# A change to a kernel

A Trainium2 kernel in raw Bass. Each change is traced through the code before it is run; then its result is given, and at the end why.

## The inputs

From the reference program:

~~~python
D_MODEL = 1024
BATCH = 1
SEQ = 256
DEPTH = 2
CHUNK = 64
HG_HEADS = 4
HG_DK = 128
HG_W = HG_HEADS * HG_DK
RET_HEADS = 4
RET_DK = 128
RET_DV = 256
RET_QK = RET_HEADS * RET_DK
RET_V = RET_HEADS * RET_DV
ML_HEADS = 4
ML_DK = 128
ML_DV = 256
ML_QK = ML_HEADS * ML_DK
ML_V = ML_HEADS * ML_DV
CONV_W = 4
D_FF = 4 * D_MODEL
EPS = 1e-6
GATE_CAP = 15.0
ROPE_BASE = 10000.0
N_EVEN = (DEPTH + 1) // 2
N_ODD = DEPTH // 2
EVEN_IN = 4 * HG_W + 2 * RET_QK + 2 * RET_V
EVEN_OUT = HG_W + RET_V
ODD_IN = 2 * ML_QK + 2 * ML_V + 2 * ML_HEADS
DEPTH_2 = 1
DN_HEADS = 4
DN_HEAD_DIM = 128
DN_WIDTH = DN_HEADS * DN_HEAD_DIM
DN_CONV = 4
DN_CHUNK = 64
MB_HEADS = 8
MB_HEAD_DIM = 64
MB_WIDTH = MB_HEADS * MB_HEAD_DIM
MB_BLOCK = 256
MB_TOPK = 3
MB_QCHUNK = 32
N_BRANCH = 2
IN_COLS = 4 * DN_WIDTH + 2 * DN_HEADS + 4 * MB_WIDTH + N_BRANCH * D_MODEL
NORM_EPS = 1e-6
_drawn_inputs = setup_inputs
def setup_inputs(seed=0):
    out = dict(first_inputs(seed))
    for name, value in second_inputs(seed + 1).items():
        if name != "x":
            out[name + "_2"] = value
    return out
def setup_inputs(seed=0):
    import zlib
    import numpy as np
    out = dict(_drawn_inputs(seed))
    spreads = {}
    factors = {'hg_lower_bound': 2.918,
     'od_conv_b': 7.428,
     'g_pre_2': 8.0,
     'g_post_2': 8.0,
     'a_log_2': 5.963,
     'dn_norm_g_2': 8.0}
    for name, (base, spread) in spreads.items():
        noise = np.random.default_rng([zlib.crc32(name.encode()), seed]).standard_normal(out[name].shape)
        drawn = base * np.exp(spread * noise) if base else spread * noise
        out[name] = jnp.asarray(drawn.astype(out[name].dtype))
    for name, factor in factors.items():
        out[name] = (out[name] * factor).astype(out[name].dtype)
    return out
~~~

## The kernel

This version passes the check below. Parts that the changes do not touch are left out, as marked.

~~~python
from contextlib import ExitStack
import numpy as np
import concourse.bass as bass
import concourse.mybir as mybir
from concourse.alu_op_type import AluOpType as ALU
F32 = mybir.dt.float32
F32R = mybir.dt.float32r
BF16 = mybir.dt.bfloat16
ACT = mybir.ActivationFunctionType
AX = mybir.AxisListType.X
P = 128
T = 256
TT = T // P
D = 1024
DC = D // P
# ... lines 16 to 19 left out
TILE = 2048
RAW = 5
SPLIT = 4
# ... lines 23 to 68 left out
TILES = plan_tiles()
FIRST = {}
LAST = {}
# ... lines 72 to 74 left out
    LAST[_t[0]] = _n + 1
# ... lines 76 to 105 left out
_LIN = plan_lin()
LIN = {name.lstrip("*"): n for n, name in enumerate(_LIN)}
# ... lines 108 to 115 left out
def constants():
    f = np.float32
    s, t = np.arange(P)[:, None], np.arange(P)[None, :]
    ident = np.eye(P, dtype=f)
# ... lines 120 to 129 left out
    half = dk // 2
    freq = f(10000.0) ** (-np.arange(half, dtype=f) / f(half))
    ang = (np.arange(T, dtype=f)[None, :] * freq[:, None]).astype(f).astype(np.float64)
    cos, sin = np.cos(ang), np.sin(ang)
    even = {"decay": np.concatenate(decay, 1), "cos": np.concatenate([np.tile(cos, (2, 2))], 1),
            "sin": np.concatenate([np.tile(-sin, (1, 2)), np.tile(sin, (1, 2))], 0)}
    return table, {k: v.astype(f) for k, v in even.items()}
def offsets(table):
    at, out = 0, {}
# ... lines 139 to 142 left out
_C, _CE = constants()
C_AT, C_W = offsets(_C)
CE_AT, CE_W = offsets(_CE)
# ... lines 146 to 162 left out
            ydn=11264, s=8192, pt=11264, ymb=7168, mix=4096, sig_gm0=8192, sig_gm1=9216)
ARENA = 17920
E_AT = dict(qs=0, k=1024, b=2048, D=3072, Z0=4096, Z1=5120, scd=6144, sco=7168, vhg=7680, rq=8704, rk=9728,
            ghg=10752, rv=11776, gret=13824, swap_rq=13824, swap_rk=14848, even=15872, y=0, pt=3072, junk=4608)
# ... lines 167 to 173 stand in the diff
    with ExitStack() as ctx:
        def sb(name, shape, dt=F32):
            return ctx.enter_context(nc.sbuf_tensor(name, shape, dt))
        def sem(name):
            return ctx.enter_context(nc.semaphore(name))
        raw_at = -(-nc.sbuf_base // 32) * 32
        raw = sb("raw", [P, RAW, TILE])
        w_lo = nc.alloc_sbuf_tensor_at("w_lo", [P, RAW, TILE], F32R, offset=raw_at)
        w_hi = sb("w_hi", [P, SPLIT, TILE], F32R)
        x = sb("x", [P, TT, D])
        h_both = sb("h_both", [P, 12, 2, T], F32R)
        h_hi, h_lo = h_both[:, :, 0, :], h_both[:, :, 1, :]
# ... lines 186 to 190 left out
        cst = sb("cst", [P, C_W])
        msk = sb("msk", [P, P + 7 * 64], mybir.dt.uint16)
        stat = sb("stat", [P, 160])
        ada_col = sb("ada_col", [P, 16])
        gat = sb("gat", [P, 80])
        arena = sb("arena", [P, ARENA])
        lin = [ctx.enter_context(nc.psum_tensor(f"lin{i}", [P, 1024], F32)) for i in range(2)]
        acc = ctx.enter_context(nc.psum_tensor("acc", [P, 2048], F32))
        wg = h_hi[:, 8, 0:128].rearrange("p (k a m) -> p k a m", k=DC, a=2)
        wg_hi, wg_lo = wg[:, :, 0, :], wg[:, :, 1, :]
        def col(name, i=0, n=1, rows_=P):
            return colbuf[0:rows_, COL[name] + i:COL[name] + i + n]
        def const_of(name, rows_=P):
            return cst[0:rows_, C_AT[name][0]:C_AT[name][1]]
        ident, ones = const_of("ident"), const_of("ones")
# ... lines 206 to 218 left out
        def own_blocks(ap, b, at=None):
            c = 64 * b if at is None else at
# ... lines 221 to 223 left out
        def ev(name, n=1024, off=0):
            return arena[:, E_AT[name] + off:E_AT[name] + off + n]
        def ev_const(name):
            a, b = CE_AT[name]
            return arena[:, E_AT["even"] + a:E_AT["even"] + b]
        loaded = [sem(f"loaded{i}") for i in range(RAW)]
        x_loaded = [sem(f"x_loaded{i}") for i in range(TT)]
        first_loaded = sem("first_loaded")
# ... lines 232 to 237 stand in the diff
        s_small = sem("small_loaded")
        s_const = sem("const_loaded")
        s_even = sem("even_loaded")
        acc_done = sem("acc_done")
        s_row = sem("row_loaded")
        hi_done = sem("hi_done")
# ... lines 244 to 249 left out
        ss_ready = sem("ss_ready")
        ms_ready = sem("ms_ready")
        sd_ready = sem("sd_ready")
        xn_ready = sem("xn_ready")
        ht_hi = sem("ht_hi")
# ... lines 255 to 340 left out
            def after(s, n=1):
                seen[s.name] = seen.get(s.name, 0) + n
                eng.wait_ge(s, seen[s.name])
            return after
        def filled(eng, name):
            if name in SPECIAL:
                eng.wait_ge(lin_special, SPECIAL[name] + 1)
            else:
                eng.wait_ge(tile_used, ORDINAL[LAST[name]])
        def pair(name):
            return lin[LIN[name] % 2]
# ... lines 352 to 355 left out
        def freed(name):
            return lin_free[LIN[name] % 2]
        def read_out(eng, name):
            eng.wait_ge(freed(name), LIN[name] // 2 + 1)
# ... lines 360 to 364 left out
        def stages(*s):
            order = ["even", "mlp0", "odd", "mlp1", "second"]
            return stop is None or order.index(s[0]) <= order.index(stop)
        n_tiles = len(TILES)
        if stop is not None:
            n_tiles = {"even": LAST["ev_out"], "mlp0": LAST["down0_7"], "odd": LAST["od_out"],
                       "mlp1": LAST["down1_7"], "second": len(TILES)}[stop]
        @block.sync
        def _(sp):
            for t in range(TT):
# ... lines 375 to 382 stand in the diff
                    sp.wait_ge(tile_used, ORDINAL[n - RAW] + 1)
                sp.dma_start(raw[:, n % RAW, :], weights[n]).then_inc(loaded[n % RAW], 16)
            updates = {"even": 1, "mlp0": 2, "odd": 3, "mlp1": 4, "second": 5, None: 5}[stop]
            for t in range(TT):
                for c in range(2):
                    if t == 1 and c == 1:
                        continue
                    sp.wait_ge(x_done, 2 * (TT * (updates - 1) + t) + c + 1)
                    sp.dma_start(out[0, t * P:(t + 1) * P, c * 512:(c + 1) * 512], x[:, t, c * 512:(c + 1) * 512]).then_inc(s_out, 16)
            sp.wait_ge(s_out, 16 * 2 * TT)
        @block.gpsimd
        def _(pool):
            pool.wait_ge(loaded[1], 16)
            pool.dma_start(msk[:, :], masks).then_inc(s_even, 16)
            pool.dma_start(arena[:, E_AT["even"]:E_AT["even"] + CE_W], const_even).then_inc(s_even, 16)
            for i in range({"even": 1, "mlp0": 2, "odd": 3, "mlp1": 4}.get(stop, 6)):
# ... lines 399 to 420 left out
                pool.dma_start(rowbuf[:, :], rows[i:i + 1, :].to_broadcast([P, D])).then_inc(s_row, 16)
        @block.tensor
        def _(pe):
# ... lines 424 to 429 left out
            def high_tile(n):
                pe.wait_ge(hi_done, ORDINAL[n] + 1)
                return w_hi[:, ORDINAL[n] % SPLIT, :]
            def low_tile(n):
                pe.wait_ge(tile_split, n + 1)
                return w_lo[:, n % RAW, :]
            def project_feature_major(name, halves=(0, 1), between=None):
                if 0 in halves:
                    open_pair(name)
                for i in halves:
                    n = FIRST[name] + i
                    hi = high_tile(n)
                    for b in range(2):
                        for k in range(DC):
                            w = slice(k * 256 + b * P, k * 256 + (b + 1) * P)
                            o = pair(name)[:, (2 * i + b) * T:(2 * i + b + 1) * T]
                            h = chunk(k)
                            pe.matmul(o, hi[:, w], h[0], start=b == 0 and k == 0, stop=False)
                            pe.matmul(o, hi[:, w], h[1], start=False, stop=False)
                            if between and b == 1 and k == 3:
                                between()
                    lo = low_tile(n)
                    for b in range(2):
                        for k in range(DC):
                            w = slice(k * 256 + b * P, k * 256 + (b + 1) * P)
                            mm = pe.matmul(pair(name)[:, (2 * i + b) * T:(2 * i + b + 1) * T], lo[:, w], chunk(k)[0], start=False,
                                           stop=b == 1 and k == DC - 1)
                    mm.then_inc(tile_used, 1)
            def project_both_parts(name, j):
# ... lines 459 to 461 left out
                hi = high_tile(n)
# ... lines 463 to 473 left out
            def project_token_major(name, halves=(0, 1), token_tiles=(0, 1), between=None):
                if 0 in halves and 0 in token_tiles:
                    open_pair(name)
                for i in halves:
                    n = FIRST[name] + i
                    hi = high_tile(n)
# ... lines 480 to 495 left out
            def row_products(n, j, t, cs, part_of, first, last, column=lambda t, c: t * 1024 + c * 512):
                hi = high_tile(n)
# ... lines 498 to 637 left out
            def column_as_row(out, j):
                return pe.transpose(out, stat[:, j:j + 1].to_broadcast([P, P]), ident)
# ... lines 640 to 703 left out
            warm = arena[:, WARM:WARM + 256].bitcast(BF16)
            pe.wait_ge(warm_ready, 1)
            for t in range(TT):
# ... lines 707 to 739 stand in the diff
                if l == 0:
                    q, k = ev("qs"), ev("k")
                else:
# ... lines 743 to 749 stand in the diff
                        mm = pe.matmul(acc[:, a + h * P:a + (h + 1) * P], k[:, h * T:h * T + P],
                                       q[:, h * T + P:(h + 1) * T], start=True, stop=True)
                elif l == 7:
# ... lines 753 to 755 left out
                else:
                    for i in range(8):
                        for b in range(2):
                            o = acc[64 * b:64 * b + 64, a + 64 * i:a + 64 * (i + 1)]
                            c = i * P + 64 * b
# ... lines 761 to 767 stand in the diff
            level_scores(0)
            project_token_major("hi", (1,))
            level_scores(1)
            project_token_major("hg", (0,))
            level_scores(2)
            project_token_major("hg", (1,))
            level_scores(3)
            project_feature_major("rq", (0,))
            level_scores(4)
            project_feature_major("rq", (1,))
            project_feature_major("rk", (0,))
            level_scores(5)
            project_feature_major("rk", (1,))
            level_scores(6)
            project_token_major("rv0", (0,))
# ... lines 783 to 792 left out
            head_outputs(acc[:, 0:1024], 128, hg_pt, lambda h, s: ev("vhg", P, s * 512 + h * P)).then_inc(o_done, 1)
# ... lines 794 to 811 left out
            head_outputs(acc, 256, causal_pt(E_AT["pt"]), lambda h, s: ev("rv", 256, s * 1024 + h * 256)).then_inc(o_done, 1)
# ... lines 813 to 1125 left out
        def _(act):
            after = counter(act)
            steps = [0]
            split_next = [0]
            def link(ins):
                steps[0] += 1
                ins.then_inc(act_step, 1)
                act.wait_ge(act_step, steps[0])
            def split_until(n):
                for j in range(split_next[0], min(n, n_tiles)):
                    if is_ada(j):
                        continue
                    o = ORDINAL[j]
                    act.wait_ge(loaded[j % RAW], 16 * (j // RAW + 1))
                    if o >= SPLIT:
                        act.wait_ge(tile_used, o - SPLIT + 1)
                    act.copy(w_hi[:, o % SPLIT, :], raw[:, j % RAW, :]).then_inc(hi_done, 1)
                split_next[0] = max(split_next[0], min(n, n_tiles))
            def ahead(name):
                split_until(past(name, 3))
            def root():
                after(ms_ready)
                s = root.width
                act.activation(stat[:, 32:32 + s], stat[:, 16:16 + s], ACT.Sqrt).then_inc(sd_ready, 1)
# ... lines 1150 to 1153 left out
            def tile_root(t):
                after(ms_ready)
                act.activation(stat[:, 32 + t:33 + t], stat[:, 16 + t:17 + t], ACT.Sqrt, scale=1.0 / D).then_inc(sd_ready, 1)
            def squares(src, t, c):
                at = 4096 + t * D + c * 512
                act.activation(arena[:, at:at + 512], src, ACT.Square, accum_out=stat[:, 2 * t + c:2 * t + c + 1]).then_inc(ss_ready, 1)
# ... lines 1160 to 1168 left out
            def boundary(name, names, gain, bias=None):
# ... lines 1170 to 1176 left out
                def x_root(t):
                    after(ms_ready)
                    act.activation(stat[:, 34 + t:35 + t], stat[:, 18 + t:19 + t], ACT.Sqrt, scale=1.0 / D).then_inc(sd_ready, 1)
                def h_part(t, b):
# ... lines 1181 to 1188 left out
                    ins.then_inc(ht_hi if bias is None or b == 0 else freed(names[t]), 1)
# ... lines 1190 to 1222 left out
            def lead_out(name, t, func, scaled=True):
# ... lines 1224 to 1230 left out
                act.activation(arena[:, z:z + 512], acc[:, t * 512:(t + 1) * 512], func,
                               scale=r_of(t) if scaled else 1.0).then_inc(z_out, 1)
            def gate_rows_out():
                after(gates_done)
                act.copy(arena[0:16, CROSS:CROSS + 512], acc[0:16, 1536:2048]).then_inc(gate_rows, 1)
            def all_partitions_out():
                after(rb_done)
                act.copy(arena[:, LEAD["r"]:LEAD["r"] + T], acc[:, 1024:1024 + T]).then_inc(r_ready, 1)
            def r_of(t):
                return stat[:, 10 + t:11 + t]
            def to_h(names, gain, bias=None, dst=h_hi, first=0):
                for i, name in enumerate(names):
                    filled(act, name)
                    for c in range(4):
                        k = first + 4 * i + c
                        ins = act.activation(dst[:, k, :], pair(name)[:, c * T:(c + 1) * T], ACT.Identity,
                                             scale=gain(k), bias=0.0 if bias is None else bias(k))
                        if c % 2 == 1:
                            ins.then_inc(ht_hi, 1)
            def head_squares(width, junk):
# ... lines 1251 to 1253 left out
                ins.then_inc(ss_ready, 1)
                root.width = TT * H
                root()
            def mlp(l):
# ... lines 1258 to 1262 left out
                for i in range(8):
# ... lines 1264 to 1267 left out
                    if i == 0:
                        after(turned_back)
                        act.copy(r, acc[:, 0:1024]).then_inc(relu_ready, 1)
                    else:
                        for j in range(2):
                            act.wait_ge(tile_used, ORDINAL[FIRST[name] + j] + 1)
                            act.copy(cross(j), part_of_pair(f"{name}.{j}", 1)).then_inc(cross_read, 1)
# ... lines 1275 to 1278 left out
                    if i < 7:
                        split_until(past(f"up{l}_{i}", 4))
            act.dma_start(cst[:, 0:P], const[:, 0:P]).then_inc(s_ident, 16)
# ... lines 1282 to 1317 stand in the diff
            def swap_halves(name):
                filled(act, name)
                to = ev(f"swap_{name}")
                act.copy(to[0:64, :], pair(name)[64:128, :])
                act.copy(to[64:128, :], pair(name)[0:64, :]).then_inc(swap_ready, 1)
            def copy_out(name, dst, func=ACT.Copy, splits=True):
                if splits:
                    ahead(name)
                filled(act, name)
                act.activation(dst.rearrange("p (t c) -> p t c", t=TT) if len(dst.shape) == 2 else dst,
# ... lines 1328 to 1343 stand in the diff
            level_exp()
            split_until(14)
            swap_halves("rq")
            level_exp()
            split_until(15)
# ... lines 1349 to 1371 stand in the diff
            boundary("ev_out", ("n0c0", "n0c1"), lambda k: col("n0m", k))
            mlp(0)
            gate_weights("wg1")
            boundary("down0_7", ("n1a0", "n1a1"), lambda k: col("n1g", k))
            def row(i, base=O_AT["rows"]):
                return arena[0:H, base + i * T:base + (i + 1) * T]
            def conv_silu(dst, bias=None):
                after(conv_ready)
                silu(dst, bias)
            def silu(dst, bias=None):
                for b in range(4):
                    d = arena[:, dst + b * T:dst + (b + 1) * T]
                    ins = act.activation(d, d, ACT.Silu, bias=0.0 if bias is None else col(bias[0], bias[1] + b))
# ... lines 1385 to 1396 stand in the diff
            gate_rows_out()
            ahead("mq")
            all_partitions_out()
            after(z_gate)
            act.activation(gate("z", 16), gate("z", 16), ACT.Tanh, scale=1 / 15.0).then_inc(tanh_done, 1)
            copy_out("mq", arena[:, O_AT["pre"]:O_AT["pre"] + 1024])
            after(abs_ready)
            act.activation(gate("e"), gate("mag"), ACT.Exp, scale=-1.0).then_inc(exp_ready, 1)
# ... lines 1405 to 1407 left out
            ahead("mk")
            split_until(LAST["mk"] + 4)
            split_until(LAST["mv0"] + 3)
            scaled_out("mv0", odd_half("v", 0))
# ... lines 1412 to 1418 left out
            act.activation(w, w, ACT.Exp, scale=-1.0).then_inc(w_exp_ready, 1)
# ... lines 1420 to 1438 left out
            def root_lengths():
                after(ms_ready)
                act.activation(stat[:, 32:40], stat[:, 16:24], ACT.Sqrt).then_inc(sd_ready, 1)
# ... lines 1442 to 1456 left out
            act.activation(gate("e"), gate("mag"), ACT.Exp, scale=-1.0).then_inc(exp_ready, 1)
# ... lines 1458 to 1467 left out
            act.copy(at("qg", 512), acc[:, 512:1024]).then_inc(deg_read, 1)
# ... lines 1469 to 1481 left out
            act.copy(at("beta"), pair("dbeta")[:, :]).then_inc(freed("dbeta"), 1)
# ... lines 1483 to 1500 left out
            ins.then_inc(freed("dvt"), 1)
            evac = {4: "bv", 6: "bz"}
            for l in range(2, 8):
# ... lines 1504 to 1510 left out
                if l < 7:
                    act.copy(at("Pm", 512), acc[:, 0:512]).then_inc(p_copied, 1)
                else:
                    act.copy(low("Pm", 1), acc[64:P, 0:512]).then_inc(p_copied, 1)
# ... lines 1515 to 1517 left out
                if l == 5:
                    act.copy(whole_ones, ones)
                    act.copy(gate_part(f_hi), ada_acc[:, :, :].rearrange("p i c -> p (i c)")).then_inc(gate_cast, 1)
            copy_out("gd0", at("sig_gd0"), ACT.Sigmoid)
            after(u_done)
            act.activation(at("wt", 512), acc[:, 512:1024], ACT.Copy, scale=-1.0).then_inc(wt_ready, 1)
            after(s_done)
            act.copy(at("S", 512), acc[:, 1024:1536]).then_inc(wt_ready, 1)
# ... lines 1526 to 1555 left out
        def _(dve):
            after = counter(dve)
            steps = [0]
            split_next = [0]
            def link(ins):
                steps[0] += 1
                ins.then_inc(dve_step, 1)
                dve.wait_ge(dve_step, steps[0])
            def split_until(n):
                for j in range(split_next[0], min(n, n_tiles)):
                    r = raw[:, j % RAW, :]
                    if is_ada(j):
                        i, part = int(TILES[j][0][3:]), TILES[j][4] // 512
                        dve.wait_ge(loaded[j % RAW], 16 * (j // RAW + 1))
                        if i >= 2 and part == 0:
                            dve.wait_ge(lin_special, SPECIAL[f"ada{i - 2}"] + 1)
                        a = ada_acc[:, i % 2, :]
                        for k in range(4):
                            w = r[:, k * 512:(k + 1) * 512]
                            ck = stat[:, 48 + 4 * part + k:49 + 4 * part + k]
                            if part == 0 and k == 0:
                                link(dve.tensor_scalar(a, w, ck, None, ALU.mult))
                            elif k < 3:
                                link(dve.scalar_tensor_tensor(a, w, ck, a, ALU.mult, ALU.add))
                            else:
                                dve.scalar_tensor_tensor(a, w, ck, a, ALU.mult, ALU.add).then_inc(tile_split, 1)
                                dve.wait_ge(tile_split, j + 1)
                        continue
                    o = ORDINAL[j]
                    dve.wait_ge(hi_done, o + 1)
                    hi = w_hi[:, o % SPLIT, :]
                    dve.tensor_tensor(w_lo[:, j % RAW, :], r, hi.bitcast(F32), ALU.subtract).then_inc(tile_split, 1)
                split_next[0] = max(split_next[0], min(n, n_tiles))
            def ahead(name):
                split_until(past(name, 3))
# ... lines 1591 to 1595 left out
            def after_squares(t):
                after(ss_ready)
                dve.tensor_scalar(stat[:, 16 + t:17 + t], stat[:, 2 * t:2 * t + 1], stat[:, 2 * t + 1:2 * t + 2], EPS * D,
                                  ALU.add, ALU.add).then_inc(ms_ready, 1)
# ... lines 1600 to 1602 left out
            def tile_root(t, meanwhile=lambda: None):
                after_squares(t)
                meanwhile()
                root_of(t)
            def to_h(names, gain, bias=None, dst=(h_hi, h_lo), first=0):
                for i, name in enumerate(names):
                    for c in range(4):
# ... lines 1610 to 1613 left out
                        hi = dst[0][:, k, :].bitcast(F32)
# ... lines 1615 to 1621 left out
                    ins.then_inc(freed(name), 1)
# ... lines 1623 to 1638 left out
            def boundary(name, names, gain, bias=None):
# ... lines 1640 to 1644 left out
                def x_scale(t):
                    after(sd_ready)
                    r = stat[:, 10 + t:11 + t]
                    dve.reciprocal(r, stat[:, 34 + t:35 + t]).then_inc(r_done, 1)
                    after(r_done)
                    if bias is not None:
                        at = LEAD["xs"] + t * D
                        dve.tensor_scalar(arena[:, at:at + D], x[:, t, :], r, None, ALU.mult).then_inc(xn_ready, 1)
                def h_part(t, b):
# ... lines 1654 to 1657 left out
                    ks = range(4 * b, 4 * b + 4)
# ... lines 1659 to 1662 left out
                    if bias is None:
                        for k in ks:
                            ins = dve.scalar_tensor_tensor(of(h_lo, k), src(k), gain(k), of(h_hi, k).bitcast(F32), ALU.mult, ALU.subtract)
                        ins.then_inc(ht_ready if b == 0 else freed(names[t]), 1)
# ... lines 1667 to 1669 left out
                    hi, lo = (part[:, 4 * b:4 * b + 4, t * P:(t + 1) * P] for part in (h_hi, h_lo))
                    link(dve.tensor_copy(hi, whole))
                    dve.tensor_tensor(lo, whole, hi.bitcast(F32), ALU.subtract).then_inc(ht_ready, 1)
# ... lines 1673 to 1691 left out
                else:
# ... lines 1693 to 1697 left out
                    after(ss_ready)
                    row_gain(1, 0, row)
                    split_until(past(name, 2))
                    tile_root(1, lambda: row_gain(1, 1, row))
# ... lines 1702 to 1704 left out
                    x_scale(1)
                    split_until(past(name, 4))
                    h_part(1, 0)
# ... lines 1708 to 1737 stand in the diff
                dve.tensor_tensor(wg_lo, w, wg_hi.bitcast(F32), ALU.subtract).then_inc(wg_ready, 1)
            hl = col("hlb", 0, 12).rearrange("p (r h) -> p r h", r=3)
            link(dve.tensor_tensor(stat[:, 84:88], hl[:, 0, :], hl[:, 1, :], ALU.max))
            link(dve.tensor_tensor(stat[:, 84:88], stat[:, 84:88], hl[:, 2, :], ALU.max))
            for r in range(3):
                ins = dve.tensor_tensor(stat[:, 60 + 4 * r:64 + 4 * r], hl[:, r, :], stat[:, 84:88], ALU.subtract)
            ins.then_inc(diff_ready, 1)
            after(decay_ready)
            link(dve.tensor_tensor(stat[:, 84:88], stat[:, 72:76], stat[:, 76:80], ALU.add))
            link(dve.tensor_tensor(stat[:, 84:88], stat[:, 84:88], stat[:, 80:84], ALU.add))
            link(dve.reciprocal(stat[:, 84:88], stat[:, 84:88]))
# ... lines 1749 to 1755 stand in the diff
            ins.then_inc(f_gate_ready, 1)
            dve.wait_ge(f_gate_ready, 1)
            dve.tensor_scalar(ev("k"), ev("Z0"), -1.0, 1.0, ALU.mult, ALU.add).then_inc(z_ready, 1)
# ... lines 1759 to 1765 stand in the diff
            link(ins)
            def diffs(l):
                m = (LEVELS + [128])[l - 1]
                if m < 64:
# ... lines 1770 to 1772 left out
                    edge = b[:, :, 0, m - 1:m].to_broadcast([P, n, m])
                    dve.tensor_tensor(d[:, :, 1, :], b[:, :, 1, :], edge, ALU.subtract)
                    dve.tensor_tensor(d[:, :, 0, :], edge, b[:, :, 0, :], ALU.subtract).then_inc(diff_ready, 1)
# ... lines 1776 to 1778 left out
                def end(c):
                    return b[:, :, c, 63:64].to_broadcast([P, H, 64])
# ... lines 1781 to 1802 left out
            def keep(l):
# ... lines 1804 to 1814 left out
                src = acc[:, a:a + 512].rearrange("p (n t) -> p n t", n=8)
                msk_l = level_mask(l).rearrange("p (o t) -> p o t", o=1).to_broadcast([P, 8, 64])
                dve.copy_predicated(ev("sco", 512).rearrange("p (n t) -> p n t", n=8), msk_l, src).then_inc(level_free, 1)
# ... lines 1818 to 1824 stand in the diff
                for j in range(2):
                    s = slice(j * 512, (j + 1) * 512)
                    dve.tensor_tensor(ev(dst)[:, s], pair(name)[:, s], ev_const("cos"), ALU.mult)
                    ins = dve.tensor_tensor(swap[:, s], swap[:, s], ev_const("sin"), ALU.mult)
                    if j == 1:
                        ins.then_inc(freed(name), 1)
                dve.wait_ge(freed(name), LIN[name] // 2 + 1)
                dve.tensor_tensor(ev(dst), ev(dst), swap, ALU.add).then_inc(rope_ready, 1)
# ... lines 1833 to 1864 left out
            def half(ap, j):
# ... lines 1866 to 1868 left out
            scaled_heads(128, lambda t, h: ev("y", P, t * 1536 + h * P), range(H),
                         lambda t, h: ev("ghg", P, t * 512 + h * P)).then_inc(o_used, 1)
# ... lines 1871 to 1886 left out
            scaled_heads(256, y_ret, (0, 1), lambda t, h: ev("gret", 256, t * 1024 + h * 256)).then_inc(o_used, 1)
# ... lines 1888 to 1892 left out
            dve.tensor_tensor(y_last, y_last, half(ev("gret", 2048), 1), ALU.mult).then_inc(o_used, 1)
# ... lines 1894 to 1896 left out
            def mlp(l):
                ahead(f"up{l}_0")
                every = arena[:, LEAD["r"]:LEAD["r"] + T].rearrange("p (o t) -> p o t", o=1).to_broadcast([P, 4, T])
                for i in range(8):
# ... lines 1901 to 1905 left out
                    if i > 0:
                        at = 8192 + (i % 2) * 1024
                        for j in range(2):
# ... lines 1909 to 1911 left out
                            ins.then_inc(freed(f"{name}.{j}"), 1)
# ... lines 1913 to 1915 left out
                        dve.scalar_tensor_tensor(z, z, 0.0, every, ALU.max, ALU.mult).then_inc(relu_ready, 1)
# ... lines 1917 to 1923 left out
                    dve.tensor_tensor(f_lo[:, i % 2, :, :], squares.rearrange("p (c t) -> p c t", c=4), f_hi[:, i % 2, :, :].bitcast(F32),
                                      ALU.subtract).then_inc(f_ready, 1)
                    if ada_summed(l, i - 2):
                        ada_columns(int(ada_summed(l, i - 2)[3:]))
            def ada_columns(i):
                filled(dve, f"ada{i}")
                p = pair(f"ada{i}")[:, 0:4]
                if i < 2:
                    dve.tensor_tensor(ada_col[:, 4 * i:4 * i + 4], p, col("bshift", 4 * i, 4), ALU.add).then_inc(freed(f"ada{i}"), 1)
                else:
                    j = 4 * (i - 2)
                    dst = ada_col[:, 8 + j:12 + j]
                    dve.tensor_tensor(dst, p, col("bscale", j, 4), ALU.add).then_inc(freed(f"ada{i}"), 1)
# ... lines 1937 to 1960 left out
            def rest_of_log1p():
                q, q2, e, sp = (gate(n) for n in ("q", "q2", "e", "sp"))
# ... lines 1963 to 1996 left out
            every = arena[:, LEAD["r"]:LEAD["r"] + T].rearrange("p (o t) -> p o t", o=1).to_broadcast([P, 4, T])
# ... lines 1998 to 2066 left out
            bias = col("dtb", 0, 8).rearrange("p (o h) -> p o h", o=1).to_broadcast([P, TT, 8])
# ... lines 2068 to 2116 left out
                        ins = dve.tensor_scalar(at("D", 64, c), pair("drow")[:, c:c + 64], stat[:, j:j + 1], 0.0, ALU.subtract, ALU.min)
# ... lines 2118 to 2134 left out
            link(dve.tensor_tensor(at("at"), at("D"), at("beta"), ALU.mult))
# ... lines 2136 to 2138 left out
            dve.tensor_tensor(at("at"), at("at"), acc[:, 0:1024], ALU.mult).then_inc(at_ready, 1)
# ... lines 2140 to 2285 left out
~~~

## The check

Each version is built for the chip and then run in the instruction-level simulator with its race detector on. The run must end, and the outputs must be finite and agree with the reference within bounds. A version can fail by a data race, a semaphore race, a deadlock, NaN or inf, wrong values, a read of memory that it has not written, or a refusal by the build. The simulator fills memory that was never written with NaN and refuses most reads of bytes that still belong to an earlier tile. The race detector takes semaphore waits and drains, with what follows from them, as order. Queue order serves between TensorE's matmuls and transposes, except in the row-tile case below; on another engine it does not order a compute instruction's write after an earlier compute instruction's read, whatever the distance. It also counts as data races, when nothing orders them, two engines on one PSUM bank and 32-partition quadrant, reads included; two matmuls from different row tiles of one tiling mode into one bank and quadrant; and two Pool instructions in which different Q7 cores both read or both write the same 16 partitions, the cores being counted from each operand's start partition. A wait on an engine's compute instruction covers its earlier compute instructions. Most reads of SBUF or PSUM bytes last written under another tensor's name are refused, padding included.

## Change 1, to the kernel above

~~~diff
--- before.py
+++ after.py
@@ -167,7 +167,7 @@
 LEAD = dict(xs=8192, bias=4096, z=11264, r=17664)
 GATE = dict(z=0, src=16, mag=24, e=32, q=40, q2=48, sp=56, sum=64, ealog=72)
 GATE_ACC = dict(z=1536, sum=1568, m=1584, row=1664)
-WARM, WARM_UP = 11264, (16, 4, 6)
+WARM, WARM_UP = 11264, (8, 2, 7)
 CROSS = 12288
 SUMS = ["ev_out", "down0_7", "od_out", "down1_7", "out"]
 def build(nc, weights, cols, rows, const, const_even, masks, x_in, out, stop=None):
@@ -232,6 +232,11 @@
         first_hi = sem("first_hi")
         first_lo = sem("first_lo")
         x_turned = sem("x_turned")
+        x_r = sem("x_r")
+        x_r_turned = sem("x_r_turned")
+        z0_ready = sem("z0_ready")
+        qs_ready = sem("qs_ready")
+        turns_ready = sem("turns_ready")
         h_lo_done = sem("h_lo_done")
         warm_ready = sem("warm_ready")
         s_ident = sem("ident_loaded")
@@ -375,8 +380,9 @@
                 sp.dma_start(x[:, t, :], x_in[0, t * P:(t + 1) * P, :]).then_inc(x_loaded[t], 16)
             sp.dma_start(raw[:, 0, 0:1024], weights[0][:, 0:1024]).then_inc(first_loaded, 16)
             sp.dma_start(raw[:, 0, 1024:2048], weights[0][:, 1024:2048]).then_inc(loaded[0], 16)
-            sp.dma_start(cst[:, P:C_W], const[:, P:C_W]).then_inc(s_const, 16)
             for n in range(1, n_tiles):
+                if n == 2:
+                    sp.dma_start(cst[:, P:C_W], const[:, P:C_W]).then_inc(s_const, 16)
                 if n >= RAW and is_ada(n - RAW):
                     sp.wait_ge(tile_split, n - RAW + 1)
                 elif n >= RAW:
@@ -707,33 +713,44 @@
                 for _ in range(WARM_UP[t]):
                     pe.matmul(lin[1][:, 0:512], warm[:, 0:P], warm, start=True, stop=True)
                 pe.wait_ge(s_ident, 16)
-                for c in range(2):
-                    after(xn_ready)
-                    for k in range(4 * c, 4 * c + 4):
-                        at = LEAD["xs"] + t * D + k * P
-                        mm = pe.transpose(acc[:, k * T + t * P:k * T + (t + 1) * P], arena[:, at:at + P], ident)
-                        if t == 1 and k % 2 == 1:
-                            mm.then_inc(x_turned, 1)
+                pe.wait_ge(x_loaded[t], 16)
+                for k in range(DC):
+                    mm = pe.transpose(acc[:, k * T + t * P:k * T + (t + 1) * P], x[:, t, k * P:(k + 1) * P], ident)
+                    if t == 1 and k % 2 == 1:
+                        mm.then_inc(x_turned, 1)
             for _ in range(WARM_UP[2]):
                 pe.matmul(lin[1][:, 0:512], warm[:, 0:P], warm, start=True, stop=True)
             def first_projection(name):
                 open_pair(name)
-                hi = high_tile(0)
-                for part, done in ((h_hi, ht_hi), (h_lo, h_lo_done)):
-                    for k in range(DC):
-                        if k % 2 == 0:
-                            after(done)
+                for half in range(2):
+                    ks = range(4 * half, 4 * half + 4)
+                    if half == 0:
+                        pe.wait_ge(first_hi, 1)
+                    else:
+                        high_tile(0)
+                    for part, done in ((h_hi, ht_hi), (h_lo, h_lo_done)):
+                        for k in ks:
+                            if k % 2 == 0:
+                                after(done)
+                            for b in range(2):
+                                w = slice(k * 256 + b * P, k * 256 + (b + 1) * P)
+                                pe.matmul(pair(name)[:, b * T:(b + 1) * T], w_hi[:, 0, w], part[:, k, :],
+                                          start=part is h_hi and b == 0 and k == 0, stop=False)
+                    if half == 0:
+                        pe.wait_ge(first_lo, 1)
+                    else:
+                        low_tile(0)
+                    for k in ks:
                         for b in range(2):
-                            pe.matmul(pair(name)[:, b * T:(b + 1) * T], hi[:, k * 256 + b * P:k * 256 + (b + 1) * P], part[:, k, :],
-                                      start=part is h_hi and b == 0 and k == 0, stop=False)
-                pe.wait_ge(first_lo, 1)
-                for k in range(DC):
-                    if k == 4:
-                        low_tile(0)
-                    for b in range(2):
-                        mm = pe.matmul(pair(name)[:, b * T:(b + 1) * T], w_lo[:, 0, k * 256 + b * P:k * 256 + (b + 1) * P],
-                                       h_hi[:, k, :], start=False, stop=k == DC - 1 and b == 1)
+                            w = slice(k * 256 + b * P, k * 256 + (b + 1) * P)
+                            mm = pe.matmul(pair(name)[:, b * T:(b + 1) * T], w_lo[:, 0, w], h_hi[:, k, :], start=False,
+                                           stop=k == DC - 1 and b == 1)
                 mm.then_inc(tile_used, 1)
+            def first_r():
+                after(x_r, 2)
+                for t in range(TT):
+                    mm = column_as_row(acc[:, 1024 + t * P:1024 + (t + 1) * P], 10 + t)
+                mm.then_inc(x_r_turned, 1)
             def level_scores(l):
                 if l >= 2:
                     pe.wait_ge(level_free, l - 1)
@@ -743,7 +760,7 @@
                     q = k = ev(f"Z{l % 2}")
                 after(z_ready)
                 if l == 0:
-                    read_out(pe, "hq")
+                    after(qs_ready)
                 a = (l % 2) * 1024
                 if l == 8:
                     for h in range(H):
@@ -761,7 +778,7 @@
                             mm = pe.matmul(o, k[:, c:c + 64], q[:, c:c + 64], start=True, stop=True)
                 mm.then_inc(level_done, 1)
             first_projection("hf")
-            project_feature_major("hf", (1,))
+            project_feature_major("hf", (1,), first_r)
             project_feature_major("hq")
             pe.wait_ge(s_const, 16)
             project_token_major("hi", (0,))
@@ -1282,36 +1299,40 @@
             act.dma_start(colbuf[:, :], cols).then_inc(s_small, 16)
             act.wait_ge(warm_ready, 1)
             act.activation(stat[:, 159:160], stat[:, 158:159], ACT.Sqrt)
+            def first_high(ks):
+                for k in ks:
+                    if k % 2 == 0:
+                        after(x_turned)
+                    ins = act.activation(h_hi[:, k, :], acc[:, k * T:(k + 1) * T], ACT.Identity, scale=col("n0g", k), bias=0.0)
+                    if k % 2 == 1:
+                        ins.then_inc(ht_hi, 1)
+            act.wait_ge(s_small, 16)
+            first_high(range(4))
+            act.wait_ge(first_loaded, 16)
+            act.copy(w_hi[:, 0, 0:1024], raw[:, 0, 0:1024]).then_inc(first_hi, 1)
+            first_high(range(4, 8))
+            act.wait_ge(loaded[0], 16)
+            act.copy(w_hi[:, 0, 1024:2048], raw[:, 0, 1024:2048]).then_inc(hi_done, 1)
+            split_next[0] = 1
+            split_until(2)
             for t in range(TT):
                 act.wait_ge(x_loaded[t], 16)
                 for c in range(2):
                     squares(x[:, t, c * 512:(c + 1) * 512], t, c)
                 tile_root(t)
-            act.wait_ge(first_loaded, 16)
-            act.copy(w_hi[:, 0, 0:1024], raw[:, 0, 0:1024]).then_inc(first_hi, 1)
-            act.wait_ge(loaded[0], 16)
-            act.copy(w_hi[:, 0, 1024:2048], raw[:, 0, 1024:2048]).then_inc(hi_done, 1)
-            split_next[0] = 1
-            act.wait_ge(s_small, 16)
-            for k in range(DC):
-                if k % 2 == 0:
-                    after(x_turned)
-                ins = act.activation(h_hi[:, k, :], acc[:, k * T:(k + 1) * T], ACT.Identity, scale=col("n0g", k), bias=0.0)
-                if k % 2 == 1:
-                    ins.then_inc(ht_hi, 1)
-            split_until(2)
             def gate_weights(name):
                 act.copy(wg_hi, col(name, 0, 64).rearrange("p (k m) -> p k m", k=DC)).then_inc(wg_hi_ready, 1)
             after(diff_ready)
             act.activation(stat[:, 72:84], stat[:, 60:72], ACT.Exp).then_inc(decay_ready, 1)
             ahead("hf")
-            filled(act, "hf")
-            act.activation(ev("Z0"), pair("hf")[:, :], ACT.Sigmoid).then_inc(freed("hf"), 1)
-            ahead("hq")
-            filled(act, "hq")
-            act.activation(ev("qs"), pair("hq")[:, :], ACT.Silu).then_inc(freed("hq"), 1)
+            read_out(act, "hf")
+            act.activation(ev("Z0"), ev("Z0"), ACT.Sigmoid).then_inc(z0_ready, 1)
+            split_until(LAST["hq"] + 2)
             after(f_gate_ready)
             act.activation(ev("D"), ev("Z0"), ACT.Ln).then_inc(logf_ready, 1)
+            ahead("hq")
+            read_out(act, "hq")
+            act.activation(ev("qs"), ev("qs"), ACT.Silu).then_inc(qs_ready, 1)
             def level_exp():
                 after(diff_ready)
                 act.activation(ev("D"), ev("D"), ACT.Exp).then_inc(decay_ready, 1)
@@ -1328,16 +1349,25 @@
                                pair(name)[:, :].rearrange("p (t c) -> p t c", t=TT), func).then_inc(freed(name), 1)
             def half_of(name, j):
                 return ev(name, 2048).rearrange("p (t c) -> p t c", t=TT)[:, :, j * 512:(j + 1) * 512]
+            def scaled_out(name, dst, func=ACT.Copy):
+                ahead(name)
+                filled(act, name)
+                for t in range(TT):
+                    ins = act.activation(dst[:, t, :], pair(name)[:, t * 512:(t + 1) * 512], func, scale=r_of(t))
+                ins.then_inc(freed(name), 1)
+            def by_token(ap):
+                return ap.rearrange("p (t c) -> p t c", t=TT)
+            after(x_r, 2)
             split_until(8)
             level_exp()
             split_until(9)
-            copy_out("hi", ev("vhg"))
+            scaled_out("hi", by_token(ev("vhg")))
             level_exp()
             split_until(10)
             level_exp()
             split_until(11)
             level_exp()
-            copy_out("hg", ev("ghg"), ACT.Silu)
+            scaled_out("hg", by_token(ev("ghg")), ACT.Silu)
             split_until(12)
             level_exp()
             split_until(13)
@@ -1349,23 +1379,23 @@
             level_exp()
             swap_halves("rk")
             split_until(17)
-            copy_out("rv0", half_of("rv", 0))
+            scaled_out("rv0", half_of("rv", 0))
             split_until(19)
             after(o_done)
             head_squares(128, E_AT["junk"])
-            copy_out("rv1", half_of("rv", 1))
+            scaled_out("rv1", half_of("rv", 1))
             split_until(21)
             def y_gain(k):
                 return col("hgn") if k >= 8 else col("retn", k % 2)
             to_h(["y0a"], y_gain, first=8)
             act.wait_ge(rope_ready, 2)
-            copy_out("rg0", half_of("gret", 0), ACT.Silu)
+            scaled_out("rg0", half_of("gret", 0), ACT.Silu)
             split_until(22)
             after(o_done)
             head_squares(256, E_AT["junk"])
             split_until(23)
             to_h(["y0b"], y_gain, first=0)
-            copy_out("rg1", half_of("gret", 1), ACT.Silu)
+            scaled_out("rg1", half_of("gret", 1), ACT.Silu)
             split_until(24)
             to_h(["y0c"], y_gain, first=4)
             act.activation(stat[:, 48:56], col("c", 0, 8), ACT.Silu).then_inc(c_ready, 1)
@@ -1385,12 +1415,6 @@
                 ins.then_inc(silu_ready, 1)
             def odd_half(name, j):
                 return arena[:, O_AT[name]:O_AT[name] + 2048].rearrange("p (t c) -> p t c", t=TT)[:, :, j * 512:(j + 1) * 512]
-            def scaled_out(name, dst, func=ACT.Copy):
-                ahead(name)
-                filled(act, name)
-                for t in range(TT):
-                    ins = act.activation(dst[:, t, :], pair(name)[:, t * 512:(t + 1) * 512], func, scale=r_of(t))
-                ins.then_inc(freed(name), 1)
             split_until(past("mq", 2))
             lead_out("mq", 0, ACT.Copy)
             lead_out("mq", 1, ACT.Copy)
@@ -1708,30 +1732,30 @@
                     h_part(1, 1)
             dve.memset(arena[:, WARM:WARM + 256], 0.0)
             dve.memset(stat[:, 158:159], 1.0).then_inc(warm_ready, 1)
-            for t in range(TT):
-                after(ss_ready)
-                tile_root(t)
-                for c in range(2):
-                    at = LEAD["xs"] + t * D + c * 512
-                    dve.tensor_scalar(arena[:, at:at + 512], x[:, t, c * 512:(c + 1) * 512], stat[:, 8 + t:9 + t], None,
-                                      ALU.mult).then_inc(xn_ready, 1)
             def first_low(c):
                 w = slice(c * 1024, (c + 1) * 1024)
                 return dve.tensor_tensor(w_lo[:, 0, w], raw[:, 0, w], w_hi[:, 0, w].bitcast(F32), ALU.subtract)
+            def first_h_low(ks):
+                for k in ks:
+                    if k % 2 == 0:
+                        after(ht_hi)
+                    ins = dve.scalar_tensor_tensor(h_lo[:, k, :], acc[:, k * T:(k + 1) * T], col("n0g", k), h_hi[:, k, :].bitcast(F32),
+                                                   ALU.mult, ALU.subtract)
+                    if k % 2 == 1:
+                        ins.then_inc(h_lo_done, 1)
+            dve.wait_ge(s_small, 16)
+            first_h_low(range(4))
             after(first_hi)
             first_low(0).then_inc(first_lo, 1)
-            dve.wait_ge(s_small, 16)
-            for k in range(DC):
-                if k % 2 == 0:
-                    after(ht_hi)
-                ins = dve.scalar_tensor_tensor(h_lo[:, k, :], acc[:, k * T:(k + 1) * T], col("n0g", k), h_hi[:, k, :].bitcast(F32),
-                                               ALU.mult, ALU.subtract)
-                if k % 2 == 1:
-                    ins.then_inc(h_lo_done, 1)
+            first_h_low(range(4, 8))
             dve.wait_ge(hi_done, 1)
             first_low(1).then_inc(tile_split, 1)
             split_next[0] = 1
             split_until(2)
+            for t in range(TT):
+                after_squares(t)
+                after(sd_ready)
+                dve.reciprocal(stat[:, 10 + t:11 + t], stat[:, 32 + t:33 + t]).then_inc(x_r, 1)
             def gate_weights(name):
                 after(wg_hi_ready)
                 w = col(name, 0, 64).rearrange("p (k m) -> p k m", k=DC)
@@ -1749,7 +1773,14 @@
             link(dve.tensor_tensor(stat[:, 84:88], stat[:, 72:76], stat[:, 84:88], ALU.mult))
             link(dve.tensor_scalar(stat[:, 60:64], stat[:, 84:88], -1.0, 1.0, ALU.mult, ALU.add))
             ahead("hf")
-            dve.wait_ge(freed("hf"), LIN["hf"] // 2 + 1)
+            every = ev("rv", T).rearrange("p (o t) -> p o t", o=1).to_broadcast([P, 4, T])
+            def by_head(ap):
+                return ap.rearrange("p (h t) -> p h t", h=4)
+            after(x_r_turned)
+            link(dve.tensor_copy(ev("rv", T), acc[:, 1024:1024 + T]))
+            filled(dve, "hf")
+            dve.tensor_tensor(by_head(ev("Z0")), by_head(pair("hf")[:, :]), every, ALU.mult).then_inc(freed("hf"), 1)
+            after(z0_ready)
             for h in range(H):
                 ins = dve.tensor_scalar(ev("Z0", T, h * T), ev("Z0", T, h * T), stat[:, 60 + h:61 + h], stat[:, 84 + h:85 + h],
                                         ALU.mult, ALU.add)
@@ -1759,7 +1790,7 @@
             link(dve.memset(ev("scd"), 0.0))
             link(dve.memset(ev("sco", 512), 0.0))
             dve.wait_ge(s_const, 16)
-            ahead("hq")
+            split_until(LAST["hq"] + 2)
             after(logf_ready)
             for h in range(H):
                 ins = dve.tensor_tensor_scan(ev("b", T, h * T), const_of("reset"), ev("D", T, h * T), 0.0, ALU.mult, ALU.add)
@@ -1818,7 +1849,13 @@
                 dve.wait_ge(level_free, l + 1)
             dve.wait_ge(s_even, 32)
             diffs(1)
-            read_out(dve, "hq")
+            turns = by_head(arena[:, E_AT["even"] + CE_AT["cos"][0]:E_AT["even"] + CE_AT["sin"][1]])
+            dve.tensor_tensor(turns, turns, every, ALU.mult).then_inc(turns_ready, 1)
+            ahead("hq")
+            filled(dve, "hq")
+            dve.tensor_tensor(by_head(ev("qs")), by_head(pair("hq")[:, :]), every, ALU.mult).then_inc(freed("hq"), 1)
+            after(qs_ready)
+            dve.wait_ge(turns_ready, 1)
             def rope(name, dst):
                 after(swap_ready)
                 swap = ev(f"swap_{name}")
~~~

### Trace

1. Hunks in order.
 - `WARM_UP` becomes (8, 2, 7): counts of warm matmuls into `lin[1]`.
 - New semaphores `x_r`, `x_r_turned`, `z0_ready`, `qs_ready`, `turns_ready`.
 - SP: the `cst[:, P:C_W]` load moves to just before tile 2.
 - PE: transposes read `x[:, t, ...]` directly instead of scaled copies in the arena. `first_projection` runs by halves. New `first_r` writes `acc[:, 1024:1280]`. `level_scores(0)` waits for `qs_ready`. `first_r` is the `between` of hf's second half.
 - ACT: `first_high` in halves, the copies of tile 0, `split_until(2)`, then `squares` and `tile_root`. Sigmoid and Silu run in place on `Z0` and `qs`. `scaled_out` replaces `copy_out` for hi, hg, rv and rg, and moves up from the odd layer.
 - DVE: the xs scaling is removed and `first_h_low` comes in halves. A new loop of `after_squares(t)`, `after(sd_ready)` and `reciprocal` writes `stat[:, 10:12]`. `every` sits in `ev("rv", T)`, and Z0, the turns and qs are multiplied by it.

2. Warm-up and transposes. `dve.memset(arena[:, WARM:WARM + 256], 0.0)` precedes `warm_ready`, and PE waits for that. The region 11264:11520 is unchanged. The counts alter only how often the same matmul runs. PE now has `pe.wait_ge(x_loaded[t], 16)` before it reads `x[:, t, :]`, and SP's DMA on that semaphore is the writer. `ident` is guarded by `s_ident`. Transposes of t=0 and t=1 fill columns k*256..k*256+255 of `acc`, and `x_turned` rises on t=1's k = 1, 3, 5, 7, after t=0's on the same queue. Closed.

3. Does the halved projection deadlock? ACT: `first_high(range(4))` takes `x_turned` 1 and 2, and raises `ht_hi` to 2. It copies the low half of `w_hi` (`first_hi`=1), then `first_high(range(4, 8))` reaches `ht_hi`=4, and the second copy gives `hi_done`=1. DVE: `first_h_low(range(4))` takes `ht_hi` 1, 2 and gives `h_lo_done` 2; `first_low(0)` gives `first_lo`; the second half gives `h_lo_done` 4, then `first_low(1)` gives `tile_split` 1. PE needs `first_hi`, `ht_hi` 1..2, `h_lo_done` 1..2, `first_lo`, then `hi_done` 1, `ht_hi` 3..4, `h_lo_done` 3..4, `tile_split` 1. Each comes earlier in its producer. The first matmul alone has `start=True`; under the PSUM rule of the Trainium skill that clears the bits of its bank, and both 256-column outputs lie in that one bank, so b=1's first matmul overwrites. Closed.

4. SP order: `loaded[1]` comes from n=1, before the moved constant load. The consumers `pe.wait_ge(s_const, 16)` and `dve.wait_ge(s_const, 16)` remain. Closed.

5. The statistics. ACT for each t:
 `squares(x[:, t, c * 512:(c + 1) * 512], t, c)` for c in 0, 1, each with `accum_out=stat[:, 2 * t + c:...]` and `.then_inc(ss_ready, 1)`. So t=0 yields `ss_ready` 1 (stat 0) and 2 (stat 1); t=1 yields 3 (stat 2) and 4 (stat 3). Then `tile_root(t)` waits for `ms_ready`.
 DVE for each t: `after_squares(t)` holds one `after(ss_ready)` and then a `tensor_scalar` that reads `stat[:, 2t:2t+1]` and `stat[:, 2t+1:2t+2]`. The counter is `seen[s.name] = seen.get(s.name, 0) + n` with n=1.
 The removed loop had `after(ss_ready)` and then `tile_root(t)`, which calls `after_squares(t)`: two waits per tile, matching two increments. The new loop keeps only one.
 Question: does anything else order the read of stat 1 after its write?

6. Trip t=0: DVE waits for `ss_ready` >= 1, met by the c=0 square. It then reads stat 1, written by the c=1 square whose increment makes 2. Earlier DVE waits on ACT are `ht_hi` up to 4, `first_hi`, `hi_done` 1, and `hi_done` 2 inside `split_until(2)` if tile 1 is an ordinary weight tile. All of those ACT instructions precede the squares in ACT's order. None covers the c=1 square. The read of stat 1 is unordered against its write: a data race on SBUF.
 Could timing hide it? The detector works from waits, not from elapsed time, so a square that happens to be complete still leaves the pair unordered.

7. Trip t=1: DVE waits for `ss_ready` >= 2, which the t=0 squares meet. It reads stat 2 and 3. ACT issues the t=1 squares after its Sqrt for t=0, whose `sd_ready` increment is what DVE waited for in trip 0. After that only a one-column `reciprocal` separates DVE from the read, while ACT has 512-column activations to do. By the Trainium skill on ScalarE, each such activation costs about 0.83 ns per element plus a fixed part, roughly 0.6 µs. So the read very likely comes before the writes, on columns not yet written by any printed line. That is a second race and possibly a NaN. Trip 0 is met earlier.
 The deficit also persists: after the loop DVE has counted 2 of 4 increments, so each later `after(ss_ready)` on DVE is two behind ACT.

8. `first_r` and `acc`. `after(x_r, 2)` waits for both reciprocals, then `column_as_row` writes `acc[:, 1024:1280]`, bank 2. Do ACT or DVE still read bank 2, which held k=4 and 5? PE has already waited for all of `ht_hi` and `h_lo_done` 4 in `first_projection`. DVE copies the bank out after `x_r_turned`. `level_scores(1)`, which starts its writes at column 1024, comes after a `z_ready` that DVE raises later than its copy. Closed.

9. The buffer `every`, arena 11776:12032 under `rv`. Is it overwritten early? `scaled_out("rv0", ...)` on ACT writes it. ACT passed `read_out(act, "hq")`, met by the DVE multiply of qs, and the turns multiply precedes that on DVE; a wait covers earlier instructions. No printed DVE line reads `every` after that. The constants in `turns` are guarded by `s_even` 32. Closed.

10. Z0 and qs in place. The squares' junk at 4096:6144 overlaps Z0 and Z1. DVE writes Z0 after `sd_ready` 2, which covers the squares of t=1. ACT's Sigmoid waits for `freed("hf")`, and DVE then waits for `z0_ready`. For qs, ACT waits for `freed("hq")`, and DVE and PE wait for `qs_ready`. ACT's Ln and its wait on `f_gate_ready` come before the hq wait, and DVE raises `f_gate_ready` before it needs `logf_ready`. No cycle appears in the printed lines. `scaled_out` reads stat 10 and 11 after `after(x_r, 2)`.

11. Forecast. The earliest fault, certain on every schedule, is the DVE read of `stat[:, 1:2]` with only `ss_ready` >= 1 awaited. The t=1 read of stat 2 and 3 is worse in value but later. The run should be stopped by a data race in the new `after_squares` loop.

Verdict before the run: it fails with a data race (chance of passing: 4 in 100).

### Result

The version failed with a data race.

~~~text
RaceCondition: Single-core race (core 0)
READ(stat) without proper synchronization with prior op WRITE(stat) which is Activation instruction #16, but this READ is only synchronized with Activation instructions through #15.
Prior Instruction I-6100 : ACT Activation out=[dt.float32@arena_set+4608:[[17920, 128], [1, 512]], dt.float32@stat_set+1:[[160, 128], [1, 1]]] in=[dt.float32@x_set+512:[[2048, 128], [1, 512]], 0, 1, 0] func=ActivationFunctionType.Square  update:S[ss_ready]++1
Current Instruction I-7178 : DVE TensorScalarPtr wait:S[ss_ready]>=1 out=[dt.float32@stat_set+16:[[160, 128], [1, 1]]] in=[dt.float32@stat_set:[[160, 128], [1, 1]], dt.float32@stat_set+1:[[160, 128], [1, 1]], 0.001024] op0=AluOpType.add reverse0=False op1=AluOpType.add reverse1=False apply_transpose=False is_tensor_scalar_addr=False is_scalar_tensor_tensor=False is_tensor_tensor_scan=False negate_second_output=False  update:S[ms_ready]++1
~~~

## Trying a fix

Steps 5 and 6 found this fault. I-7178 waits only for `S[ss_ready]>=1`; its second input, `stat_set+1`, is the output of I-6100, Activation instruction #16, while the wait covers #15. Each tile needs a second counted wait, which also closes step 7's read.

~~~diff
--- before.py
+++ after.py
@@ -1754,4 +1754,5 @@
             split_until(2)
             for t in range(TT):
+                after(ss_ready)
                 after_squares(t)
                 after(sd_ready)
~~~

The loop now waits for `ss_ready` 2 and then 4, each raised by ACT before it waits for `ms_ready`, so both reads are ordered, no cycle arises, and later counts match again. What remains is a fault hidden behind this one: left-out head scaling might overwrite `stat[:, 10:12]` before the last `scaled_out`, or a buffer might be reused too early. Neither shows in the printed lines, so a pass is likely. Chance of passing: 88 in 100.

The patched version passed the check.

The run confirms that a second counted wait per tile closes the reported race and that no hidden fault stops the check; the patched version was not run on a chip. This cures the fault and adds no more order than the reads need. It gives up no part of the change. The overwriting of `stat[:, 10:12]` that the forecast feared was a guess at left-out lines, and the passing run does not bear it out.

## Why change 1 failed

The rule comes from the code's own counts: a wait for at least a count orders only the increments it reaches, and `after_squares` counts one of its tile's two. The old loop had its own `after(ss_ready)` before `tile_root(t)`, and that protected the same helper. The Trainium skill's big-picture page calls unsynchronised access to the same memory a real hazard; a chip would likely read stale sums at t=1 and get a wrong reciprocal (not run).

The trace in hindsight. Step 5 decided it, by setting two increments per tile against one wait, and step 6 reached the exact pair of the message; both hold. Step 7's second race at t=1, on stat 2 and 3, follows from the counts, but no run reached it; its "possibly a NaN" stays open. The patched version has neither that race nor the deficit of 2 of 4. Its pass is consistent with the closings in steps 3, 4, 8, 9 and 10. Step 6 left open whether tile 1 is an ordinary weight tile, since the tile plan is left out; the verdict did not need it.

To carry over. When a loop is rewritten to call a helper directly, count the semaphore increments per trip against the waits, including a wait that stood in the deleted caller, and check that the last wait covers every column the helper reads.
